# Attention-LRU, product-key expert, state-space and dilated-attention blocks with adaptive modulation

A Trainium2 kernel in Tile, and a series of changes to it. Each change is traced through the code, then its result is given.

The kernel keeps 256 tokens of width 2048 in SBUF as `x` and runs `mixers`, `peer`, `ssd` and `dilated` over them. Weights arrive through the generator `parts`, which loads a `w` tile by DMA, splits it into `wh` and `wl` on ScalarE and VectorE, and hands these parts to TensorE matmuls that accumulate in PSUM. Beside the weights, `ada_step` loads one modulation column at a time into the same `w` tag, reduces it against `cb` into `self.mod`, and every sixteenth step calls `ada_end` to add the bias and, for two parts in three, one. The pace is `self.rate` steps per weight unit, and `ada_until` issues whatever steps are still missing at fixed points. Side generators advanced by `tick` are interleaved with the matmuls, while Tile orders accesses to each tile and gives slots in the order of first writes.

## The inputs

The reference program's inputs, by name, type and shape:

~~~text
x: float32 [1, 256, 2048]
g_mix: float32 [1, 2048]
w_in: float32 [1, 2048, 3584]
sink: float32 [1, 16]
conv_w: float32 [1, 4, 1024]
conv_b: float32 [1, 1024]
fwd_wa: float32 [1, 16, 64, 64]
fwd_ba: float32 [1, 1024]
fwd_wx: float32 [1, 16, 64, 64]
fwd_bx: float32 [1, 1024]
fwd_lam: float32 [1, 1024]
bwd_wa: float32 [1, 16, 64, 64]
bwd_ba: float32 [1, 1024]
bwd_wx: float32 [1, 16, 64, 64]
bwd_bx: float32 [1, 1024]
bwd_lam: float32 [1, 1024]
g_attn_out: float32 [1, 1024]
g_lru_out: float32 [1, 1024]
w_out: float32 [1, 2048, 2048]
g_ffn: float32 [1, 2048]
w_pq: float32 [1, 2048, 2048]
sub_k1: float32 [1, 8, 128, 128]
sub_k2: float32 [1, 8, 128, 128]
u_emb: float32 [1, 16384, 2048]
v_emb: float32 [1, 16384, 2048]
g_final: float32 [2048]
c_2: float32 [1, 2048]
ada_w_2: float32 [2, 2048, 6144]
ada_b_2: float32 [2, 6144]
ln_g_2: float32 [2, 2048]
ln_b_2: float32 [2, 2048]
a_in_w_2: float32 [1, 2048, 10304]
a_conv_w_2: float32 [1, 4, 6144]
a_conv_b_2: float32 [1, 6144]
a_dt_bias_2: float32 [1, 64]
a_A_log_2: float32 [1, 64]
a_D_2: float32 [1, 64]
a_norm_g_2: float32 [1, 4096]
a_out_w_2: float32 [1, 4096, 2048]
kv_w_2: float32 [2048, 6144]
b_in_w_2: float32 [1, 2048, 4096]
b_out_w_2: float32 [1, 1024, 2048]
~~~

## The kernel

This version passes the check below. Parts that the changes do not touch are left out, as marked.

~~~python
from collections import deque
from contextlib import ExitStack
from itertools import chain
import numpy as np
import concourse.bass as bass
import concourse.tile as tile
from concourse import mybir
F32 = mybir.dt.float32
F32R = mybir.dt.float32r
U32 = mybir.dt.uint32
BF16 = mybir.dt.bfloat16
AF = mybir.ActivationFunctionType
ALU = mybir.AluOpType
AX = mybir.AxisListType
PSUM = bass.MemoryType.PSUM
DRAM = bass.MemoryType.DRAM
D = 2048
S = 256
KT = D // 128
ALPHA = 4.0 ** 0.25
BIG = 1e30
LRU_AT = [1, 4, 7, 9]
GELU_C = (2 / np.pi) ** 0.5
CH = 8
NC = 128 // CH
AHEAD = 3
LEAD = 6
RATE = 0.0, 0.27, 0.2, 0.5, 0.4
LN_UNITS = {0: 1, 1: 1, 2: 2, 4: 4, 8: 4, 12: 2, 14: 2}
DIL = ((128, 1), (512, 4), (2048, 16))
Q_ORDER = [h for i in range(8) for h in ((i, 4 + i) if i < 4 else (4 + i, 8 + i))]
VEC = {}
NVEC = 0
for _n, _c in (("g_mix", 16), ("conv_w", 32), ("conv_b", 8), ("bias", 32), ("lam", 16),
               ("g_attn", 8), ("g_lru", 8), ("g_ffn", 16), ("g_final", 16), ("sink", 16),
               ("ada_b", 96), ("ln_g", 32), ("ln_b", 32), ("a_conv_w", 192), ("a_conv_b", 48),
               ("a_D", 32), ("norm_g", 32), ("dt_bias", 1), ("A_log", 1)):
    VEC[_n] = (NVEC, NVEC + _c)
    NVEC += _c
def _cols(v):
    return np.asarray(v).reshape(-1, 128).T
def _wtiles(w):
    k, n = w.shape
    return np.ascontiguousarray(w.reshape(k // 128, 128, n // 128, 128).transpose(2, 1, 0, 3))
def _wrows(w, kc, nc):
    k, n = w.shape
    return np.ascontiguousarray(
        w.reshape(k // (128 * kc), kc, 128, n // nc, nc).transpose(3, 0, 2, 1, 4))
def _consts():
# ... lines 50 to 53 left out
    cos = np.tile(np.cos(ang.astype(np.float64)).astype(f).T, (4, 1))
    sin = np.tile(np.sin(ang.astype(np.float64)).astype(f).T, (4, 1))
# ... lines 56 to 72 left out
    c0 = np.concatenate([np.eye(128, dtype=f), np.ones((128, 128), f),
                         np.tile(np.arange(128, dtype=f), (128, 1))], 1)
    return (np.ascontiguousarray(c0, f), np.ascontiguousarray(c1, f), np.ascontiguousarray(c2, f))
def prepare(i):
# ... lines 77 to 109 left out
    def put(n, m):
        lo, hi = VEC[n]
        v[:m.shape[0], lo:hi] = m
    put("g_mix", _cols(i["g_mix"][0]))
    put("conv_w", _cols(i["conv_w"][0]))
# ... lines 115 to 121 left out
    put("sink", np.tile(i["sink"][0][Q_ORDER], (128, 1)))
    put("ada_b", _cols(i["ada_b_2"]))
    put("ln_g", _cols(i["ln_g_2"]))
    put("ln_b", _cols(i["ln_b_2"]))
# ... lines 126 to 130 left out
    put("A_log", i["a_A_log_2"][0][:, None])
    a["vecs"] = v
    a["c0"], a["c1"], a["c2"] = _consts()
    return a
def after(c):
    lo, hi = max(LEAD, c + 4) * CH, min(c + 5, NC) * CH
    return range(lo, max(lo, hi))
def units(a):
    t16, t4 = [KT, 128], [4, 512]
    def three(*ws):
        for k in (0, 8):
            for w in ws:
                yield w[:, k:k + 8, :], [8, 128]
# ... lines 144 to 190 left out
class Route:
    def __init__(self, prog, pool, slots, b):
        self.prog, self.nc, self.rp, self.b, self.slots = prog, prog.nc, pool, b, slots
        self.v = pool.tile([128, 16, 16], F32, name=f"v{b}")
        self.ix = pool.tile([128, 16, 16], U32, name=f"ix{b}")
        self.s = pool.tile([128, 8, 16], F32, name=f"s{b}")
        self.pos = pool.tile([128, 8, 16], U32, name=f"pos{b}")
    def top16(self, v, ix, t):
        nc = self.nc
        nc.vector.max(v[:, 0:8], t)
        nc.vector.max_index(ix[:, 0:8], v[:, 0:8], t)
        nc.vector.match_replace(t, v[:, 0:8], t, -3e38)
        nc.vector.max(v[:, 8:16], t)
        nc.vector.max_index(ix[:, 8:16], v[:, 8:16], t)
    def keys(self, n, ps):
        t = self.rp.tile([128, 128], F32, name="sc", tag="sc", bufs=4)
        self.nc.scalar.activation(t, ps, AF.Copy)
        self.top16(self.v[:, n, :], self.ix[:, n, :], t)
    def pairs(self, h):
        cand = self.rp.tile([128, 16, 16], F32, name="cand", tag="cand", bufs=2)
        self.nc.vector.tensor_tensor(cand, self.v[:, 2 * h, :, None].to_broadcast([128, 16, 16]),
                                     self.v[:, 2 * h + 1, None, :].to_broadcast([128, 16, 16]), op=ALU.add)
        self.top16(self.s[:, h, :], self.pos[:, h, :], cand.rearrange("p i j -> p (i j)"))
    def finish(self, pp):
        nc, rp, s = self.nc, self.rp, self.s
        r = rp.tile([128, 3, 128], F32, name="r", tag="rr", bufs=2)
# ... lines 217 to 219 left out
        ixf = rp.tile([128, 16, 16], BF16, name="ixf", tag="rixf")
        nc.vector.tensor_copy(ixf, self.ix)
        pi = rp.tile([128, 8, 16], U32, name="pi", tag="rpi")
        pf = rp.tile([128, 8, 16], BF16, name="pf", tag="rpf")
        eq = rp.tile([128, 8, 16, 16], BF16, name="eq", tag="req", bufs=2)
        io16 = rp.tile([128, 16], BF16, name="io16", tag="io16")
# ... lines 226 to 228 left out
        for side in range(2):
# ... lines 230 to 235 left out
            pw = rp.tile([128, 128, 16], BF16, name="pw", tag="rpw")
# ... lines 237 to 243 left out
        den = rp.tile([128, 8], F32, name="den", tag="rden")
# ... lines 245 to 247 left out
        pt = pp.tile([128, 3, 128], F32, name="pt", tag="sm")
        for i in range(3):
            nc.tensor.transpose(pt[:, i, :], r[:, i, :], self.prog.ident)
        t = slice(self.b * 128, self.b * 128 + 128)
        nc.scalar.activation(self.slots[:, 0:3, t], pt, AF.Copy)
        nc.scalar.activation(self.slots[:, 3, t], pt[:, 1, :], AF.Copy, scale=-1.0)
class Prog:
    def __init__(self, ctx, tc, a, dbg=None):
# ... lines 256 to 258 left out
        cp = ctx.enter_context(tc.tile_pool(name="const", bufs=1))
        self.wp = ctx.enter_context(tc.tile_pool(name="wp", bufs=2))
        self.mm = ctx.enter_context(tc.tile_pool(name="mm", bufs=3, space=PSUM))
        self.xd = ctx.enter_context(tc.tile_pool(name="dd", bufs=1, space=DRAM)).tile([128, KT, S], F32, name="xd")
        self.vecs = cp.tile([128, NVEC], F32, name="vecs")
        g = VEC["g_mix"][1]
        nc.scalar.dma_start(self.vecs[:, 0:g], a["vecs"][:, 0:g])
        nc.scalar.dma_start(self.vecs[:, g:], a["vecs"][:, g:])
        c0 = self.c0 = cp.tile([128, 384], F32, name="c0")
        self.ident, self.ones, self.iota = c0[:, 0:128], c0[:, 128:256], c0[:, 256:384]
        self.ntmp = 8
        self.mod = cp.tile([128, 96], F32, name="mod")
        self.lnr = cp.tile([128, 2, S], F32, name="lnr")
        self.xs = cp.tile([128, KT, 512], F32R, name="xs")
        self.cb = None
        self.adas, self.rate, self.due = 0, 0.0, 0.0
        self.plan, self.made, self.side = self.parts(), deque(), []
        self.last = None
        self.eps = {}
        for e in (1e-6, 1e-5):
            t = cp.tile([128, 1], F32, name=f"eps{len(self.eps)}")
            nc.vector.memset(t, e)
            self.eps[e] = t
    def vec(self, n, k=None):
        lo, hi = VEC[n]
        return self.vecs[:, lo:hi] if k is None else self.vecs[:, lo + k:lo + k + 1]
    def tmp(self, pool, m=128):
        return pool.tile([128, S], F32, name="tmp", tag="tmp", bufs=self.ntmp)
    def parts(self):
        nc = self.nc
        for src, shape in units(self.a):
            w = self.wp.tile([128] + shape, F32, name="w", tag="w", bufs=3)
            nc.sync.dma_start(w, src)
            step = 1024 // shape[1]
            for k in range(0, shape[0], step):
                wh = self.wp.tile([128, step, shape[1]], F32R, name="wh", tag="wh", bufs=4)
                wl = self.wp.tile([128, step, shape[1]], F32R, name="wl", tag="wl", bufs=4)
                nc.scalar.activation(wh, w[:, k:k + step, :], AF.Copy)
                nc.vector.tensor_tensor(wl, w[:, k:k + step, :], wh.bitcast(F32), op=ALU.subtract)
                yield wh, wl
            self.due += self.rate
            while self.due >= 1:
                self.due -= 1
                self.ada_step()
    def part(self, shape, ahead=AHEAD):
        while len(self.made) <= ahead:
            p = next(self.plan, None)
# ... lines 306 to 311 left out
    def tick(self):
        for g in list(self.side):
            if next(g, self) is self:
                self.side.remove(g)
    def drain(self):
        while self.side:
            self.tick()
    def split(self, dst, src):
        nc = self.nc
        nc.scalar.activation(dst[..., 0:S], src, AF.Copy)
        nc.vector.tensor_tensor(dst[..., S:2 * S], src, dst[..., 0:S].bitcast(F32), op=ALU.subtract)
    def mms(self, ps, xs, kt, first=True, last=True):
        nc = self.nc
        for j in range(0, kt, 8):
            wh, wl = self.part([8, 128])
            for k in range(8):
                nc.tensor.matmul(ps, wh[:, k, :], xs[:, j + k, :], start=first and j + k == 0, stop=False,
# ... lines 329 to 331 left out
    def gemm3(self, xs, each, start=False, between=lambda half, i: None):
        nc = self.nc
        pss = [self.mm.tile([128, 512], F32, name="mm", tag="mm") for _ in range(3)]
        def one(ps, w, j, k):
            nc.tensor.matmul(ps, w[0][:, k, :], xs[:, j + k, :], start=j + k == 0, stop=False, skip_group_check=True)
            nc.tensor.matmul(ps[:, 0:S], w[1][:, k, :], xs[:, j + k, 0:S], start=False, stop=j + k == KT - 1,
                             skip_group_check=True)
        for half in range(2):
            if half == 0 and not start:
                each(0)
                ws = [self.part([8, 128], 2 - i) for i in range(3)]
                for k in range(8):
                    for ps, w in zip(pss, ws):
                        one(ps, w, 0, k)
                continue
            for i, ps in enumerate(pss):
                if i == 0 and half == 1:
                    each(1)
                w = self.part([8, 128], AHEAD if half else 0)
                if i == 0 and half == 0:
                    self.begun = each(0)
# ... lines 353 to 356 left out
    def gemm(self, xs, kt=KT):
        ps = self.mm.tile([128, 512], F32, name="mm", tag="mm")
        self.mms(ps, xs, kt)
        return ps
    def evac(self, pool, out, ps, m=128, scale=None):
        nc = self.nc
        lo = self.tmp(pool)
        if scale is None:
            nc.scalar.activation(lo[:m], ps[:m, S:2 * S], AF.Copy)
            nc.vector.tensor_tensor(out, ps[:m, 0:S], lo[:m], op=ALU.add)
        else:
            nc.scalar.activation(lo[:m], ps[:m, S:2 * S], AF.Copy, scale=scale)
            nc.vector.scalar_tensor_tensor(out, ps[:m, 0:S], scale, lo[:m], op0=ALU.mult, op1=ALU.add)
    def queued(self, make):
        if self.last is None:
            i = make()
        else:
            with self.tc.issue_after(self.last):
                i = make()
        self.last, self.pinned = i.ins, i
    def act(self, *args, **kw):
        self.queued(lambda: self.nc.scalar.activation(*args, **kw))
    def ln_tables(self, pin=False):
        self.queued(lambda: self.nc.scalar.preload_act_table_set("natural_log_exp_and_others"))
        if pin:
            self.tc.keep_in_program_order(self.pinned)
    def rstd(self, pool, pp, tiles, n, eps):
        nc = self.nc
        ps = pp.tile([128, S], F32, name="ssum", tag="sm")
        for k, t in enumerate(tiles):
            sq = self.tmp(pool)
            nc.scalar.activation(sq, t, AF.Square)
            nc.tensor.matmul(ps, self.ones, sq, start=k == 0, stop=k == len(tiles) - 1)
        return self.inv(pool, ps, n, eps)
# ... lines 391 to 407 left out
    def square(self, pool, acc, t, first=False):
        if first:
            self.nc.scalar.activation(acc, t, AF.Square)
        else:
            sq = self.tmp(pool)
            self.nc.scalar.activation(sq, t, AF.Square)
            self.nc.vector.tensor_tensor(acc, acc, sq, op=ALU.add)
    def total(self, pp, *tiles):
        ps = pp.tile([128, S], F32, name="ssum", tag="sm")
        for i, t in enumerate(tiles):
            self.nc.tensor.matmul(ps, self.ones, t, start=i == 0, stop=i == len(tiles) - 1)
        return ps
    def norm_split(self, pool, xs, x, g, y, kt, k0=0):
        nc = self.nc
        for k in range(kt):
            t = self.tmp(pool)
            nc.vector.scalar_tensor_tensor(t, x[:, k, :], g[:, k:k + 1], y, op0=ALU.mult, op1=ALU.mult)
            self.split(xs[:, k0 + k, :], t)
    def log1p(self, pool, out, y, shape):
        nc = self.nc
        d = pool.tile(shape, F32, name="lpd", tag="lpd", bufs=1)
        s2 = pool.tile(shape, F32, name="lps", tag="lps", bufs=1)
# ... lines 430 to 438 left out
    def mixers(self, x):
        tc, nc, a = self.tc, self.nc, self.a
        with ExitStack() as st:
            cp = st.enter_context(tc.tile_pool(name="c1", bufs=1))
            tp = st.enter_context(tc.tile_pool(name="t1", bufs=2))
            pp = st.enter_context(tc.tile_pool(name="p1", bufs=4, space=PSUM))
            pq = st.enter_context(tc.tile_pool(name="q1", bufs=1, space=PSUM))
# ... lines 446 to 459 left out
            c1 = cp.tile([128, 1152], F32, name="c1")
            total = pq.tile([128, S], F32, name="po", tag="po")
            def squares(half, i):
                if i == 1:
                    for k in range(8 * half, 8 * half + 8):
                        t = self.tmp(tp)
                        nc.scalar.activation(t, x[:, k, :], AF.Square)
                        nc.tensor.matmul(total, self.ones, t, start=k == 0, stop=k == KT - 1)
# ... lines 468 to 470 left out
            rs = cp.tile([128, S], F32, name="rs")
            rst = cp.tile([128, 2], F32, name="rst")
            def scales():
                self.inv(tp, total, D, 1e-6, out=rs)
                nc.vector.tensor_tensor(cos, cos, rs, op=ALU.mult)
                nc.vector.tensor_tensor(sin, sin, rs, op=ALU.mult)
                pt = pp.tile([128, 2, 128], F32, name="pt", tag="sm")
                for b in range(2):
                    nc.tensor.transpose(pt[:, b, :], rs[:, b * 128:b * 128 + 128], self.ident)
                nc.vector.tensor_copy(rst, pt[:, :, 0])
            sp = cp.tile([128, 16], F32, name="sp")
            spn = cp.tile([128, 16], F32, name="spn")
            nbias = cp.tile([128, 32], F32, name="nbias")
            tiny = cp.tile([128, 1], F32, name="tiny")
            def small():
                za = cp.tile([128, 16], F32, name="za")
# ... lines 487 to 499 left out
            h = cp.tile([128, 8, S], F32, name="h")
            cc = cp.tile([128, 8, S], F32, name="cc", tag="cc")
            gt = cp.tile([128, 8, S], F32, name="gt", tag="gt")
            def pad(ps):
                xr = tp.tile([128, S + 3], F32, name="xr", tag="xr")
                nc.vector.memset(xr[:, 0:2], 0.0)
                nc.vector.memset(xr[:, S + 2:S + 3], 0.0)
                self.evac(tp, xr[:, 2:S + 2], ps)
                return xr
            def rec(n, xr):
                nc.vector.tensor_tensor(xr[:, 2:S + 2], xr[:, 2:S + 2], rs, op=ALU.mult)
                c = cc[:, n, :]
                nc.vector.tensor_scalar(c, xr[:, 0:S], self.vec("conv_w", n), self.vec("conv_b", n),
                                        op0=ALU.mult, op1=ALU.add)
                for j in range(1, 4):
                    nc.vector.scalar_tensor_tensor(c, xr[:, j:j + S], self.vec("conv_w", 8 * j + n), c,
                                                   op0=ALU.mult, op1=ALU.add)
            def lru(p):
                pair = 2 * p, 2 * p + 1
                gates = [tp.tile([128, 4, 128], F32, name="gates", tag="gates") for _ in pair]
# ... lines 520 to 522 left out
                e, ix, av = [tp.tile([128, 2, 2, S], F32, name=i, tag=i) for i in ("e", "ix", "av")]
                for i, n in enumerate(pair):
                    for d in range(2):
                        pa = pp.tile([128, 2, S], F32, name="pa", tag="sm")
# ... lines 527 to 576 left out
            def attend(i):
                yield
                scs, pts = [], []
                for j in range(2):
                    pS = pp.tile([128, 2, S], F32, name="pS", tag="sm")
                    r = slice(64 * j, 64 * j + 64)
                    for b in range(2):
                        nc.tensor.matmul(pS[:, b, :], qt[r, i, b * 128:b * 128 + 128], kt[r, i // 4, :],
                                         start=True, stop=True)
                    sc = tp.tile([128, 2, S], F32, name="sc", tag="sc", bufs=4)
                    scs.append(sc)
                    nc.vector.scalar_tensor_tensor(sc, pS, 0.125, local, op0=ALU.mult, op1=ALU.add)
                    m = tp.tile([128, 8], F32, name="m", tag="m", bufs=4)
# ... lines 590 to 601 left out
                for j in range(2):
                    pt = pp.tile([128, 2, 2, 128], F32, name="pt", tag="sm")
# ... lines 604 to 606 left out
                    pT = tp.tile([128, 2, S], F32, name="pT", tag="pT", bufs=4)
                    pts.append(pT)
                    nc.scalar.activation(pT, pt.rearrange("p k b q -> p k (b q)"), AF.Copy)
                yield
                po = pq.tile([128, S], F32, name="po", tag="po")
# ... lines 612 to 632 left out
            def rope(out, t):
                yield
                pr = pp.tile([128, S], F32, name="pr", tag="sm")
# ... lines 636 to 641 left out
            def turn(out):
                t = self.tmp(tp)
                self.evac(tp, t, self.gemm(xs))
                self.side.append(rope(out, t))
            kt = cp.tile([128, 2, S], F32, name="kt")
# ... lines 647 to 649 left out
            vt = cp.tile([128, 2, S], F32, name="vt")
            pv = [pp.tile([128, S], F32, name="pv", tag="sm") for _ in range(2)]
            for j in range(4):
                wh, wl = self.part([4, S])
                if j % 2:
                    self.tick()
# ... lines 656 to 666 left out
            qt = cp.tile([128, 8, S], F32, name="qt", tag="cc")
            ya = cp.tile([128, 8, S], F32, name="ya", tag="gt")
# ... lines 669 to 674 left out
            def late(n):
                yield
                if n == KT - 4:
                    total2.append(pp.tile([128, S], F32, name="ssum", tag="sm"))
# ... lines 679 to 698 left out
            def attn_out():
                while len(self.side) > 1:
                    yield
                y = self.rstd(tp, pp, [ya[:, k, :] for k in range(8)], 1024, 1e-6)
                yield
                self.norm_split(tp, xs, ya, self.vec("g_attn"), y, 8)
                yield
            self.side.append(attn_out())
            self.ada_start()
            self.rate = RATE[0]
            out(1)
            self.drain()
            self.rate = 0.0
            self.dbg("ya", ya)
            out(0)
            self.drain()
            self.dbg("x1", x)
    def peer(self, x):
        tc, nc, a = self.tc, self.nc, self.a
        HR = 33
        ACT5 = 2
        GROUPS = 3, 4
        TQ = 16
        NQ = S // TQ
        with ExitStack() as st:
            cp = st.enter_context(tc.tile_pool(name="c2", bufs=1))
            tp = st.enter_context(tc.tile_pool(name="t2", bufs=2))
            pp = st.enter_context(tc.tile_pool(name="p2", bufs=2, space=PSUM))
            vp = st.enter_context(tc.tile_pool(name="pv2", bufs=3, space=PSUM))
            dp = st.enter_context(tc.tile_pool(name="d2", bufs=1, space=DRAM))
            xs, xd = self.xs, self.xd
            slots = cp.tile([128, 4, S], F32, name="slots")
            gd = dp.tile([NQ, 128, 128, TQ], F32, name="gd")
            self.ntmp = 4
            hs = {}
            def u(n, ps=None):
                ps = ps or self.gemm(xs)
                h = x[:, n, :] if n < KT else tp.tile([128, S], F32, name="hu", tag="hu", bufs=HR)
                self.evac(tp, h, ps)
                nc.scalar.activation(h, h, AF.Gelu_apprx_tanh)
                hs[n] = h
                self.tick()
            with tc.tile_pool(name="r2", bufs=1) as rp:
                y = self.lnr[:, 0, :]
                def normed(half):
                    k = 8 * half
                    self.norm_split(rp, xs[:, k:k + 8, :], x[:, k:k + 8, :], self.vec("g_ffn")[:, k:k + 8], y, 8)
                nc.scalar.dma_start(xd, x)
                pss = self.gemm3(xs, normed)
                subk = rp.tile([128, 16, 128], F32, name="subk")
                nc.scalar.dma_start(subk, a["subk"])
                route = [Route(self, rp, slots, b) for b in range(2)]
                def keys(n, q):
                    yield
                    pk = pp.tile([128, 2, 128], F32, name="pk", tag="sm")
# ... lines 754 to 763 left out
                for n in range(16):
                    ps = self.gemm(xs) if n > 1 else pss[2 * n]
                    q = rp.tile([128, S], F32, name="q", tag="q", bufs=2)
# ... lines 767 to 776 left out
            def gates(sp):
                def parts(c):
                    o2 = sp.tile([128, 4, 128], F32, name="o2", tag="o2", bufs=sum(GROUPS))
                    o1 = sp.tile([128, 4, 128], F32, name="o1", tag="o1", bufs=sum(GROUPS))
# ... lines 781 to 793 left out
                while c < S or made:
# ... lines 795 to 799 left out
                    for g, o1, o2 in todo:
                        if g % TQ == 0:
                            stage = sp.tile([128, 128, TQ], F32, name="stage", tag="stage")
                        pg = vp.tile([128, 4, 128], F32, name="pg", tag="pv")
# ... lines 804 to 810 left out
            with tc.tile_pool(name="s2", bufs=2) as sp:
# ... lines 812 to 815 left out
            gp = st.enter_context(tc.tile_pool(name="g2", bufs=2))
            def load(c):
                G = gp.tile([128, NQ, CH, TQ], F32, name="G", tag="G")
                nc.sync.dma_start(G, gd[:, :, c * CH:c * CH + CH, :].rearrange("q p i t -> p q i t"))
                return G
            def gated(c, G):
                ps = gp.tile([128, CH, 512], F32R, name="ps", tag="ps")
# ... lines 823 to 829 left out
            G = load(0)
# ... lines 831 to 835 left out
            xo = []
            self.rate = RATE[1]
            for c in range(NC - 1):
                ps = nxt
                nxt = gated(c + 1, load(c + 1))
                for dq in range(4):
                    pv = [vp.tile([128, 512], F32, name="pv", tag="pv") for _ in range(2)]
                    for i in range(CH // 2):
                        wh, wl = self.part([2, 512])
                        for b in range(2):
                            for j in range(2):
# ... lines 847 to 851 left out
                                nc.tensor.matmul(pv[b], ll, wh[:, j, :], start=False, stop=jj == CH - 1)
                    for b in range(2):
                        o = acc[:, b, dq * 512:dq * 512 + 512]
                        if c == 0:
                            nc.vector.tensor_copy(o, pv[b])
                        else:
                            nc.vector.tensor_tensor(o, o, pv[b], op=ALU.add)
                for n in after(c):
                    u(n)
            self.rate = 0.0
            self.ada_until(32)
            self.ln_tables(True)
            ps, squares, sq = nxt, self.lnr[:, 1, :], []
            for k in range(KT):
                xo.append(tp.tile([128, S], F32, name="hu", tag="hu", bufs=HR))
                nc.scalar.dma_start(xo[k], xd[:, k, :])
            for dq in range(4):
                for k in range(4 * dq, 4 * dq + 4):
                    pt = pp.tile([128, S], F32, name="pt", tag="sm")
                    for b in range(2):
                        nc.tensor.transpose(pt[:, b * 128:b * 128 + 128], acc[:, b, k * 128:k * 128 + 128],
                                            self.ident)
                    nc.vector.tensor_tensor(xo[k], xo[k], pt, op=ALU.add)
                po = [(vp if k < 2 else self.mm).tile([128, 512], F32, name="po", tag="pv" if k < 2 else "mm")
                      for k in range(4)]
                for i in range(CH // 2):
                    wh, wl = self.part([2, 512])
                    for k in range(4):
                        for j in range(2):
                            jj = 2 * i + j
                            e = slice(k * 128, k * 128 + 128)
                            nc.tensor.matmul(po[k], wh[:, j, e], ps[:, jj, :], start=jj == 0, stop=False,
                                             skip_group_check=True)
                            nc.tensor.matmul(po[k][:, 0:S], wl[:, j, e], ps[:, jj, 0:S], start=False,
                                             stop=jj == CH - 1, skip_group_check=True)
                for k in range(4 * dq, 4 * dq + 4):
                    for lo in (0, S):
                        nc.vector.tensor_tensor(xo[k], xo[k], po[k % 4][:, lo:lo + S], op=ALU.add)
                    if k < KT - 4:
                        self.square(tp, squares, xo[k], k == 0)
# ... lines 892 to 895 left out
            gs = cp.tile([128, KT], F32, name="gs")
            nc.vector.tensor_tensor(gs, self.vec("g_final"), self.mod[:, 16:32], op=ALU.mult)
            def modulated(half):
                for k in range(8 * half, 8 * half + 8):
# ... lines 900 to 908 left out
            nc.vector.tensor_copy(self.lnr[:, 1, :], y)
            self.ntmp = 8
    def ada_start(self):
        nc, a = self.nc, self.a
        self.cb = self.cbp.tile([128, D], F32, name="cb", tag="cb")
        c = self.cb
        row = bass.AP(tensor=a["c"].tensor, offset=a["c"].offset, ap=[[0, 128], [1, D]])
        self.tc.keep_in_program_order(nc.scalar.dma_start(c, row))
        t = self.wp.tile([128, D], F32, name="w", tag="w", bufs=3)
        nc.scalar.activation(t, c, AF.Tanh, scale=0.5)
        nc.vector.scalar_tensor_tensor(c, t, 1.0, c, op0=ALU.add, op1=ALU.mult)
    def ada_step(self):
        nc, a = self.nc, self.a
        col = self.adas
        if col == 96:
            return
        self.adas += 1
        w = self.wp.tile([128, D], F32, name="w", tag="w", bufs=3)
        nc.sync.dma_start(w, a["ada"][col])
        nc.vector.scalar_tensor_tensor(w, w, 0.5, self.cb, op0=ALU.mult, op1=ALU.mult,
                                       accum_out=self.mod[:, col:col + 1])
        if self.adas % 16 == 0:
            self.ada_end(self.adas // 16 - 1)
    def ada_end(self, part):
        lo = VEC["ada_b"][0] + part * 16
        m = self.mod[:, part * 16:part * 16 + 16]
        self.nc.vector.scalar_tensor_tensor(m, m, float(part % 3 > 0), self.vecs[:, lo:lo + 16], op0=ALU.add, op1=ALU.add)
    def ada_until(self, n):
        while self.adas < n:
            self.ada_step()
    def modc(self, layer, part, k):
        c = layer * 48 + part * 16 + k
        return self.mod[:, c:c + 1]
    def residual(self, pool, x, n, ps, layer, f):
        nc = self.nc
        g = self.modc(layer, 2, n)
        t = self.tmp(pool)
        nc.scalar.activation(t, ps[:, S:2 * S], AF.Copy, scale=g)
        nc.vector.scalar_tensor_tensor(t, ps[:, 0:S], g, t, op0=ALU.mult, op1=ALU.add)
        nc.vector.scalar_tensor_tensor(x[:, n, :], x[:, n, :], f, t, op0=ALU.mult, op1=ALU.add)
    def ln_start(self, pool, pp, x, acc, last):
        self.ln, self.lns = (pool, pp, x, acc, last), []
    def ln_tile(self, k):
# ... lines 952 to 962 left out
        for j in range(4) if k == 3 else (k,):
            u = x[:, j, :]
            nc.vector.tensor_tensor(u, u, m, op=ALU.subtract)
            if j >= last:
                t = self.tmp(pool)
                nc.scalar.activation(t, u, AF.Square)
                if j == last:
                    self.lns = [pp.tile([128, S], F32, name="lns", tag="sm") for _ in range(2)]
# ... lines 971 to 980 left out
    def ln_later(self, k):
        yield
        self.ln_tile(k)
        yield
# ... lines 985 to 994 left out
    def ln_unit(self, x, k, n):
        nc = self.nc
        t = x[:, k:k + n, :]
        for i, op in ((0, ALU.mult), (1, ALU.subtract)):
            nc.vector.tensor_tensor(t, t, self.lnr[:, i, None, :].to_broadcast([128, n, S]), op=op)
    def ssd(self, x):
        tc, nc, a = self.tc, self.nc, self.a
        xs = self.xs
        with ExitStack() as st:
            cp = st.enter_context(tc.tile_pool(name="c3", bufs=1))
            tp = st.enter_context(tc.tile_pool(name="t3", bufs=2))
            pp = st.enter_context(tc.tile_pool(name="p3", bufs=5, space=PSUM))
            causal = cp.tile([128, 128], F32, name="causal")
            nc.scalar.dma_start(causal, a["c2"][:, 1536:1664])
            cw = cp.tile([128, 240], F32, name="cw")
            lo = VEC["a_conv_w"][0]
            nc.vector.tensor_scalar(cw, self.vecs[:, lo:lo + 240], 0.5, None, op0=ALU.mult)
            negA = cp.tile([64, 1], F32, name="negA")
            nc.scalar.activation(negA, self.vec("A_log")[:64], AF.Exp)
            nc.vector.tensor_scalar(negA, negA, -1.0, None, op0=ALU.mult)
            ys = cp.tile([128, 16, 512], F32R, name="ys")
            yf = cp.tile([128, 16, S], F32, name="yf")
            ac = cp.tile([128, 2, 64], F32, name="ac")
            dtc = cp.tile([128, 2, 64], F32, name="dtc")
            def steps(dp, ps):
                z = dp.tile([64, S], F32, name="z")
                self.evac(tp, z, ps, m=64)
                nc.vector.tensor_scalar(z, z, self.vec("dt_bias")[:64], None, op0=ALU.add)
                e = dp.tile([64, S], F32, name="e")
                nc.vector.scalar_tensor_tensor(e, z, -1.0, z, op0=ALU.mult, op1=ALU.min)
                nc.scalar.activation(e, e, AF.Exp)
                dt = dp.tile([64, S], F32, name="dt")
# ... lines 1027 to 1030 left out
                pt = pp.tile([128, 4, 64], F32, name="pt", tag="sm")
# ... lines 1032 to 1036 left out
            def conv(ci, out):
                ps = pss.pop(0) if pss else self.gemm(xs)
                xr = tp.tile([128, S + 3], F32, name="xr", tag="xr")
                nc.vector.memset(xr[:, 0:3], 0.0)
                self.evac(tp, xr[:, 3:S + 3], ps)
                c = tp.tile([128, S], F32, name="cv", tag="cv")
# ... lines 1043 to 1051 left out
            def xc(g, j):
                return x[:, 4 * (g % 2) + j, :]
            def yg(g, j):
                return x[:, 8 + 4 * (g % 2) + j, :]
            def inner(g):
# ... lines 1057 to 1059 left out
                pc = pp.tile([128, 384], F32, name="pc", tag="sm")
                nc.tensor.matmul(pc[:, 0:256], bt[:, 0:128], ct, start=True, stop=True)
                nc.tensor.matmul(pc[:, 256:384], bt[:, 128:256], ct[:, 128:256], start=True, stop=True)
                cb = cbs[g] = tp.tile([128, 384], F32, name="cb", tag="cb")
                for j in (0, 256):
                    nc.vector.tensor_tensor(cb[:, j:j + 128], pc[:, j:j + 128], causal, op=ALU.mult)
                nc.vector.tensor_copy(cb[:, 128:256], pc[:, 128:256])
                yield
            def by_token(g, j):
                yield
                yield
                px = pp.tile([128, 2, 2, 64], F32, name="px", tag="sm")
# ... lines 1072 to 1074 left out
                xt = xts[g, j] = tp.tile([128, 2, 2, 64], F32, name="xt", tag="xt", bufs=6)
# ... lines 1076 to 1079 left out
            def heads(g, j):
                ms = []
                for i in range(2):
                    h = 8 * g + 2 * j + i
                    pr = pp.tile([128, S], F32, name="pr", tag="sm")
# ... lines 1085 to 1087 left out
                    m = tp.tile([128, 384], F32, name="m", tag="m", bufs=4)
# ... lines 1089 to 1095 left out
                py = pp.tile([128, S], F32, name="py", tag="sm")
                xt = xts.pop((g, j))
                for i, m in enumerate(ms):
                    r = slice(64 * i, 64 * i + 64)
                    nc.tensor.matmul(py[r, :], xt[:, 0, i, :], m[:, 0:256], start=True, stop=False,
                                     skip_group_check=True)
# ... lines 1102 to 1107 left out
            def gate(g, j):
                ps = self.gemm(xs)
                z = zs[g, j] = tp.tile([128, S], F32, name="z", tag="z")
                self.evac(tp, z, ps, scale=0.5)
                t = self.tmp(tp)
                nc.scalar.activation(t, z, AF.Tanh)
                nc.vector.scalar_tensor_tensor(z, t, 1.0, z, op0=ALU.add, op1=ALU.mult)
# ... lines 1115 to 1124 left out
            def first(g, step):
                if step == 0:
                    bs[g] = tp.tile([128, S], F32, name="bt", tag="bt")
                    conv(32 + g, bs[g])
                elif step == 1:
                    cs[g] = tp.tile([128, S], F32, name="ctt", tag="ctt")
# ... lines 1131 to 1136 left out
            with tc.tile_pool(name="d3", bufs=1) as dp:
# ... lines 1138 to 1155 left out
            ga = cp.tile([128, KT], F32, name="ga")
            nc.vector.tensor_scalar(ga, self.vec("g_final"), ALPHA, None, op0=ALU.mult)
            def back(i):
                nc.scalar.dma_start(x[:, 4 * i:4 * i + 4, :], self.xd[:, 4 * i:4 * i + 4, :])
                for k in range(4 * i, 4 * i + 4):
                    nc.vector.scalar_tensor_tensor(x[:, k, :], x[:, k, :], ga[:, k:k + 1], self.lnr[:, 1, :],
                                                   op0=ALU.mult, op1=ALU.mult)
            def out_half(n, half):
                self.mms(po[n], ys if half == 0 else xs, KT, half == 0, half == 1)
# ... lines 1165 to 1167 left out
            for n in range(3):
                po[n] = self.mm.tile([128, 512], F32, name="mm", tag="mm")
# ... lines 1170 to 1181 left out
            for n in range(KT):
                if n >= 3:
                    po[n] = self.mm.tile([128, 512], F32, name="mm", tag="mm")
                    out_half(n, 0)
                if n == KT - 4:
                    self.rate = 0.0
                out_half(n, 1)
                self.residual(tp, x, n, po.pop(n), 0, 1.0)
                self.side.append(self.ln_later(n))
                self.tick()
            self.drain()
            self.ln_stats()
    def dilated(self, x, out):
        tc, nc, a = self.tc, self.nc, self.a
        slopes = (2.0 ** (-8.0 * np.arange(1, 25) / 24)).astype(np.float32).reshape(3, 8)
        sc0 = 128 ** -0.5
        with ExitStack() as st:
            cp = st.enter_context(tc.tile_pool(name="c4", bufs=1))
            tp = st.enter_context(tc.tile_pool(name="t4", bufs=2))
            pp = st.enter_context(tc.tile_pool(name="p4", bufs=5, space=PSUM))
            self.ntmp = 7
            delta = cp.tile([128, 3, 384], F32, name="delta")
            src = a["c2"][:, 0:1536].rearrange("p (g k) -> p g k", g=3)
            nc.scalar.dma_start(delta[:, :, 0:128], src[:, :, 0:128])
            nc.scalar.dma_start(delta[:, :, 128:384], src[:, :, 256:512])
            x4 = cp.tile([128, KT, 512], F32R, name="x4", tag="x4")
            xs = self.xs
            for k in range(KT):
                if k < 2 or k % 2 == 0:
                    self.ln_unit(x, k, 1 if k < 2 else 2)
                g, b = self.vec("ln_g", k), self.vec("ln_b", k)
                nc.scalar.activation(x[:, k, :], x[:, k, :], AF.Identity, scale=g, bias=b)
                nc.vector.tensor_copy(x4[:, k, 0:S], x[:, k, :])
                nc.vector.tensor_tensor(x4[:, k, S:2 * S], x[:, k, :], x4[:, k, 0:S].bitcast(F32), op=ALU.subtract)
            self.dbg("x4", x)
            def modulate():
                self.rate = 0.0
                self.ada_until(80)
                for k in range(KT):
                    t = self.tmp(tp)
                    nc.vector.tensor_scalar(t, x[:, k, :], self.modc(1, 1, k), self.modc(1, 0, k),
                                            op0=ALU.mult, op1=ALU.add)
                    self.split(xs[:, k, :], t)
                    if k % 2:
                        yield
            v = cp.tile([128, 2, 3072], F32, name="v")
            for n in range(6):
                pv = [pp.tile([128, 512], F32, name="pv", tag="sm") for _ in range(2)]
                if n == 1:
                    self.rate = RATE[3]
                if n == 3:
                    self.side.append(modulate())
                for j in range(8):
                    wh, wl = self.part([2, 512])
                    if j % 2 == 0:
                        self.tick()
                    for k in range(2):
                        for b in range(2):
                            kk = 2 * j + k
                            xh = x4[:, kk, b * 128:b * 128 + 128]
                            xl = x4[:, kk, S + b * 128:S + b * 128 + 128]
                            nc.tensor.matmul(pv[b], xh, wh[:, k, :], start=kk == 0, stop=False)
                            nc.tensor.matmul(pv[b], xh, wl[:, k, :], start=False, stop=False)
                            nc.tensor.matmul(pv[b], xl, wh[:, k, :], start=False, stop=kk == 15)
                for b in range(2):
                    nc.scalar.activation(v[:, b, n * 512:n * 512 + 512], pv[b], AF.Copy)
            self.drain()
            o = cp.tile([128, 8, S], F32, name="o")
            self.rate = RATE[4]
            def score(g, h, P, sb, q, k):
                mx, den = sb[:, 0, :], sb[:, 1, :]
                yield
                pS = pp.tile([128, 384], F32, name="pS", tag="sm")
                nc.tensor.matmul(pS[:, 0:128], q[:, 0:128], k[:, 0:128], start=True, stop=True)
                nc.tensor.matmul(pS[:, 128:384], q[:, 128:256], k, start=True, stop=True)
                nc.vector.scalar_tensor_tensor(P[:, g, :], delta[:, g, :], -float(slopes[g, h]) / sc0, pS,
                                               op0=ALU.mult, op1=ALU.add)
                m2 = sb[:, 3 + g, 0:2]
                nc.vector.tensor_reduce(m2[:, 0:1], P[:, g, 0:128], axis=AX.X, op=ALU.max)
                nc.vector.tensor_reduce(m2[:, 1:2], P[:, g, 128:384], axis=AX.X, op=ALU.max)
                nc.vector.tensor_scalar(mx[:, 2 * g:2 * g + 2], m2, -sc0, None, op0=ALU.mult)
                for b, r in ((0, slice(0, 128)), (1, slice(128, 384))):
                    nc.scalar.activation(P[:, g, r], P[:, g, r], AF.Exp, scale=sc0,
                                         bias=mx[:, 2 * g + b:2 * g + b + 1],
                                         accum_out=den[:, 2 * g + b:2 * g + b + 1])
                yield
            def mix(h, P, sb):
# ... lines 1269 to 1286 left out
                for g in range(3):
                    for b, r in ((0, slice(0, 128)), (1, slice(128, 384))):
                        nc.vector.tensor_scalar(P[:, g, r], P[:, g, r], lse[:, 2 * g + b:2 * g + b + 1], None,
                                                op0=ALU.mult)
                yield
                pts = []
                for g in range(3):
                    pt = pp.tile([128, 3, 128], F32, name="pt", tag="sm")
                    for i in range(3):
                        nc.tensor.transpose(pt[:, i, :], P[:, g, i * 128:i * 128 + 128], self.ident)
                    pT = P[:, g, :].rearrange("p (i q) -> p i q", i=3)
                    pts.append(pT)
                    nc.scalar.activation(pT, pt, AF.Copy)
                yield
                po = pp.tile([128, S], F32, name="po", tag="sm")
                for g, pT in enumerate(pts):
                    e = slice((g * 8 + h) * 128, (g * 8 + h) * 128 + 128)
                    nc.tensor.matmul(po, v[:, 0, e], pT[:, 0:2, :].rearrange("p b q -> p (b q)"),
                                     start=g == 0, stop=False, skip_group_check=True)
                    nc.tensor.matmul(po[:, 128:256], v[:, 1, e], pT[:, 2, :], start=False, stop=g == 2,
                                     skip_group_check=True)
                nc.scalar.activation(o[:, h, :], po, AF.Copy)
                yield
            for h in range(8):
                P = tp.tile([128, 3, 384], F32, name="P", tag="P")
                sb = tp.tile([128, 8, 6], F32, name="sb", tag="sb")
                for g in range(3):
                    k = tp.tile([128, S], F32, name="k", tag="k")
                    self.evac(tp, k, self.gemm(x4))
                    self.tick()
                    q = tp.tile([128, S], F32, name="q", tag="q")
# ... lines 1318 to 1321 left out
            os = cp.tile([128, 8, 512], F32R, name="os", tag="x4")
            for h in range(8):
                ps = self.gemm(xs)
                self.tick()
                z = self.tmp(tp)
                self.evac(tp, z, ps, scale=0.5)
                t = self.tmp(tp)
                nc.scalar.activation(t, z, AF.Tanh)
                nc.vector.scalar_tensor_tensor(z, t, 1.0, z, op0=ALU.add, op1=ALU.mult)
                nc.vector.tensor_tensor(z, o[:, h, :], z, op=ALU.mult)
                self.split(os[:, h, :], z)
            self.drain()
            self.ada_until(96)
            self.ln_start(tp, pp, x, o, 11)
            for n in range(KT):
                ps = self.gemm(os, 8)
                self.residual(tp, x, n, ps, 1, ALPHA)
                self.side.append(self.ln_later(n))
                self.tick()
            self.drain()
            self.ln_stats()
            for k in range(KT):
                if k in LN_UNITS:
# ... lines 1345 to 1349 left out
def program(tc, a, out):
    nc = tc.nc
    with ExitStack() as ctx:
        p = Prog(ctx, tc, a)
        xp = ctx.enter_context(tc.tile_pool(name="x", bufs=1))
        x = xp.tile([128, KT, S], F32, name="x")
        with tc.tile_pool(name="cb", bufs=1) as p.cbp:
            p.mixers(x)
            p.peer(x)
            p.rate = RATE[2]
            p.ssd(x)
            p.dilated(x, out)
def kernel(**inputs):
# ... lines 1363 to 1366 left out
    a = {n: nc.dram_tensor(n, v.shape, mybir.dt.from_np(v.dtype), kind="ExternalInput").ap()
         for n, v in arrays.items()}
    out = nc.dram_tensor("out", (128, KT, S), F32, kind="ExternalOutput").ap()
# ... lines 1370 to 1375 left out
~~~

## The check

Each version is built for the chip and then run in the instruction-level simulator with its race detector on. The run must end, and the outputs must be finite and agree with the reference within bounds. A version can fail by a data race (a PSUM bank conflict among them), a semaphore race, a deadlock, NaN or inf, wrong values, a read of memory that it has not written, or a refusal by the build. The simulator fills memory that was never written with NaN and refuses most reads of bytes that still belong to an earlier tile. Tile gives a tile its slot at its first write; tiles of one tag take their slots in the order in which the code first writes them, while other ready work may be reordered; a deadlock over slots is found when the kernel is built.

## Change 1, to the kernel above

This one passes the check and is taken as given; a later change starts from it.

~~~diff
--- before.py
+++ after.py
@@ -25,7 +25,7 @@
 NC = 128 // CH
 AHEAD = 3
 LEAD = 6
-RATE = 0.0, 0.27, 0.2, 0.5, 0.4
+RATE = 0.0, 0.33, 0.1, 0.5, 0.4
 LN_UNITS = {0: 1, 1: 1, 2: 2, 4: 4, 8: 4, 12: 2, 14: 2}
 DIL = ((128, 1), (512, 4), (2048, 16))
 Q_ORDER = [h for i in range(8) for h in ((i, 4 + i) if i < 4 else (4 + i, 8 + i))]
@@ -1331,7 +1331,6 @@
                 nc.vector.tensor_tensor(z, o[:, h, :], z, op=ALU.mult)
                 self.split(os[:, h, :], z)
             self.drain()
-            self.ada_until(96)
             self.ln_start(tp, pp, x, o, 11)
             for n in range(KT):
                 ps = self.gemm(os, 8)
~~~

## Change 2, to the kernel above

~~~diff
--- before.py
+++ after.py
@@ -25,7 +25,7 @@
 NC = 128 // CH
 AHEAD = 3
 LEAD = 6
-RATE = 0.0, 0.27, 0.2, 0.5, 0.4
+RATE = 0.0, 0.3, 0.15, 0.5, 0.4
 LN_UNITS = {0: 1, 1: 1, 2: 2, 4: 4, 8: 4, 12: 2, 14: 2}
 DIL = ((128, 1), (512, 4), (2048, 16))
 Q_ORDER = [h for i in range(8) for h in ((i, 4 + i) if i < 4 else (4 + i, 8 + i))]
@@ -1216,7 +1216,7 @@
             self.dbg("x4", x)
             def modulate():
                 self.rate = 0.0
-                self.ada_until(80)
+                self.ada_until(96)
                 for k in range(KT):
                     t = self.tmp(tp)
                     nc.vector.tensor_scalar(t, x[:, k, :], self.modc(1, 1, k), self.modc(1, 0, k),
~~~

The change sets RATE[1] to 0.3 and RATE[2] to 0.15, and makes `modulate` in `dilated` call `ada_until(96)` where it called `ada_until(80)`. Two things are to be checked: whether columns 32 to 47 of `self.mod` are finished before `residual` reads them in `ssd`, and whether the longer run of `w` tiles that `modulate` issues can take its three slots in order beside those of `parts`.

In `peer`, the loop over `range(NC - 1)` takes 15 × 4 × 4 = 240 parts of `[2, 512]`. `after(c)` gives eight indices for each `c` from 2 to 11, so 80 calls of `u` take two `[8, 128]` parts each. A `[4, 512]` or `[16, 128]` unit yields two parts, so these 400 parts are 200 units, and 0.3 per unit makes 60 steps. The three parts held ahead shift that by one step at most. The step that brings `self.adas` to 48 issues `ada_end(2)` over columns 32 to 47, inside `peer`, and Tile orders the later reads in `ssd` behind it.

In `modulate`, each `w` is written by `nc.sync.dma_start` and last touched by one VectorE instruction that needs only `w`, `self.cb` and a column of `self.mod`. A half-used unit of `parts` can keep one of the three slots; the run then passes through the other two. Earlier `w` tiles are freed by copies into `wh` and `wl`, whose slots return through matmuls on `x4`. None of those waits for `self.mod` or `xs`, so no circle forms, and later paced calls return at `col == 96`.

Verdict: it passes the check.

Result: the version passed the check.

## Change 3, to the kernel above

~~~diff
--- before.py
+++ after.py
@@ -25,7 +25,7 @@
 NC = 128 // CH
 AHEAD = 3
 LEAD = 6
-RATE = 0.0, 0.27, 0.2, 0.5, 0.4
+RATE = 0.0, 0.3, 0.15, 0.5, 0.4
 LN_UNITS = {0: 1, 1: 1, 2: 2, 4: 4, 8: 4, 12: 2, 14: 2}
 DIL = ((128, 1), (512, 4), (2048, 16))
 Q_ORDER = [h for i in range(8) for h in ((i, 4 + i) if i < 4 else (4 + i, 8 + i))]
@@ -927,12 +927,15 @@
         nc.sync.dma_start(w, a["ada"][col])
         nc.vector.scalar_tensor_tensor(w, w, 0.5, self.cb, op0=ALU.mult, op1=ALU.mult,
                                        accum_out=self.mod[:, col:col + 1])
-        if self.adas % 16 == 0:
-            self.ada_end(self.adas // 16 - 1)
-    def ada_end(self, part):
-        lo = VEC["ada_b"][0] + part * 16
-        m = self.mod[:, part * 16:part * 16 + 16]
-        self.nc.vector.scalar_tensor_tensor(m, m, float(part % 3 > 0), self.vecs[:, lo:lo + 16], op0=ALU.add, op1=ALU.add)
+        if self.adas % 48 == 0:
+            self.ada_end(col // 48)
+    def ada_end(self, layer):
+        nc = self.nc
+        s = slice(layer * 48, layer * 48 + 48)
+        lo = VEC["ada_b"][0] + layer * 48
+        nc.vector.tensor_tensor(self.mod[:, s], self.mod[:, s], self.vecs[:, lo:lo + 48], op=ALU.add)
+        s = slice(layer * 48 + 16, layer * 48 + 48)
+        nc.vector.tensor_scalar(self.mod[:, s], self.mod[:, s], 1.0, None, op0=ALU.add)
     def ada_until(self, n):
         while self.adas < n:
             self.ada_step()
~~~

The change sets RATE[1] to 0.3 and RATE[2] to 0.15, and makes `ada_end` add the bias and the one per layer of 48 columns where it did so per part of 16. Two things are to be checked: whether columns 0 to 31 of `self.mod` are complete when `peer` builds `gs` and runs `modulated`, and whether columns 32 to 47 are complete when `residual` reads them in `ssd`.

The loop in `peer` takes 240 parts of `[2, 512]` and, through 80 calls of `u`, 160 parts of `[8, 128]`: 200 units, or 60 steps at 0.3. `self.adas` passes 48 there, and `ada_end(0)` adds the bias to columns 0 to 47 and one to columns 16 to 47. `gs` and `modulated` come after that loop, so columns 0 to 31 are complete. The same call completes columns 32 to 47 before `residual` runs in `ssd`.

Layer 1 is finished only when `self.adas` reaches 96. `ssd` has 48 `conv` tiles, 32 `gate` tiles (8 groups of 4), one for the steps and 32 output halves, fewer than 120 units even with some split in two. At 0.15 they add fewer than 18 steps, and the `v` loop at 0.5 adds at most 5 before `modulate` starts. That is below 96, so `self.ada_until(80)` ends without `ada_end(1)`.

`modulate` then reads `self.modc(1, 1, k)` and `self.modc(1, 0, k)`, columns 64 to 79 and 48 to 63, as bare dot products. The scale lacks its bias and its one, the shift lacks its bias, and `xs` carries wrong values to the output.

Verdict: it gives wrong values.

Result: the version gave wrong values.

~~~text
output 0 (1, 256, 2048): relative error 7.151e-01 (under 2e-2 is asked for); farthest at (0, 68, 85): -9.707764625549316 for 5.743410587310791
~~~

## Change 4, on top of change 1

~~~diff
--- before.py
+++ after.py
@@ -25,7 +25,7 @@
 NC = 128 // CH
 AHEAD = 3
 LEAD = 6
-RATE = 0.0, 0.33, 0.1, 0.5, 0.4
+RATE = 0.0, 0.27, 0.2, 0.5
 LN_UNITS = {0: 1, 1: 1, 2: 2, 4: 4, 8: 4, 12: 2, 14: 2}
 DIL = ((128, 1), (512, 4), (2048, 16))
 Q_ORDER = [h for i in range(8) for h in ((i, 4 + i) if i < 4 else (4 + i, 8 + i))]
@@ -1199,7 +1199,7 @@
             cp = st.enter_context(tc.tile_pool(name="c4", bufs=1))
             tp = st.enter_context(tc.tile_pool(name="t4", bufs=2))
             pp = st.enter_context(tc.tile_pool(name="p4", bufs=5, space=PSUM))
-            self.ntmp = 7
+            self.ntmp = 4
             delta = cp.tile([128, 3, 384], F32, name="delta")
             src = a["c2"][:, 0:1536].rearrange("p (g k) -> p g k", g=3)
             nc.scalar.dma_start(delta[:, :, 0:128], src[:, :, 0:128])
@@ -1247,7 +1247,6 @@
                     nc.scalar.activation(v[:, b, n * 512:n * 512 + 512], pv[b], AF.Copy)
             self.drain()
             o = cp.tile([128, 8, S], F32, name="o")
-            self.rate = RATE[4]
             def score(g, h, P, sb, q, k):
                 mx, den = sb[:, 0, :], sb[:, 1, :]
                 yield
@@ -1294,7 +1293,7 @@
                     pt = pp.tile([128, 3, 128], F32, name="pt", tag="sm")
                     for i in range(3):
                         nc.tensor.transpose(pt[:, i, :], P[:, g, i * 128:i * 128 + 128], self.ident)
-                    pT = P[:, g, :].rearrange("p (i q) -> p i q", i=3)
+                    pT = tp.tile([128, 3, 128], F32, name="pT", tag="pT", bufs=2)
                     pts.append(pT)
                     nc.scalar.activation(pT, pt, AF.Copy)
                 yield
~~~

The change restores rates 0.27 and 0.2, drops RATE[4] and its assignment, sets `self.ntmp` to 4 in `dilated`, and gives `pT` its own two-slot tag. Two things are to be checked: whether the third `pT` in `mix` can get a slot when the `po` matmuls follow all three, and whether columns 80 to 95 of `self.mod` are written before `residual` reads them.

In `mix`, the third `pT` needs the slot of the first. The first is read only by the two `po` matmuls for `g == 0`, which also need `v` and a slot of `sm`, and neither depends on the third `pT`. Of the five `sm` slots, two held by `pt` return as the first two copies run, so `po` is placed, its `g == 0` matmuls run, and the slot comes free. Two slots do for the three tiles.

The 200 units of the loop in `peer` give 54 steps at 0.27. `ssd` has 48 `conv`, 32 `gate`, one steps and 32 output-half projections, fewer than 120 units, so fewer than 24 steps at 0.2. The `v` loop adds at most 5 before `modulate` sets `self.rate = 0.0` and calls `self.ada_until(80)`. `self.adas` then stands at 80 or little more, below 84.

Nothing sets the rate again, and the version it starts from has no later `ada_until`. Columns 84 to 95 of `self.mod` are written by no instruction. `residual` takes `self.modc(1, 2, n)`, column 80 + `n`, as a scale for `n` up to 15, and so reads unwritten bytes of `mod`.

Verdict: it reads memory that it has not written, or goes out of bounds.

Result: the version read memory that it had not written, or went out of bounds.

~~~text
RuntimeError: Attempt to read data for sbuf tensor mod_71 (id: 8) accessed memory that's uninitialized
~~~
